# GLA score masks shipped as float32, staged in SBUF and converted to int8 on GpSimd; program construction moved into kernel()

A Trainium2 kernel in raw Bass, reviewed for correctness before it was run.

## The reference

~~~python
import math, functools
import jax, jax.numpy as jnp
from jax import lax
import numpy as np
D_MODEL = 1024
BATCH = 1
SEQ = 128
DEPTH = 2
DEC_BATCH = 1
DEC_SEQ = 512
PAST_LEN = 256
GRID_W = 64
N_EVEN = (DEPTH + 1) // 2
N_ODD = DEPTH // 2
MIX_W = D_MODEL
HALF_W = MIX_W // 2
H_A = 4
DV_A = HALF_W // H_A
DK_A = DV_A // 2
GATE_RANK = 16
GLA_TAU = 16.0
GLA_CHUNK = 64
HD_B = 128
H_B = HALF_W // HD_B
KV_B = H_B // 2
HY_W = HALF_W
FILT_EMB = 33
FILT_BANDS = (FILT_EMB - 1) // 2
FILT_HID = 64
HY_MIN_DECAY = math.log(1e-2) / 1.5
HY_MAX_DECAY = math.log(1e-2) / 0.3
H_D = 4
V_D = HALF_W // H_D
NOPE_D = V_D
ROPE_D = NOPE_D // 2
Q_RANK = D_MODEL // 4
KV_RANK = D_MODEL // 8
FFN_H = -(-8 * D_MODEL // (3 * 256)) * 256
ROPE_THETA = 10000.0
Q_BLOCK = 128
EPS = 1e-6
EVEN_SIZES = [H_A * DK_A, H_A * DK_A, H_A * DV_A, H_A * DV_A, GATE_RANK, GATE_RANK, H_B * HD_B, KV_B * HD_B, KV_B * HD_B]
EVEN_SPLITS = [int(s) for s in np.cumsum(EVEN_SIZES)[:-1]]
IN_EVEN = sum(EVEN_SIZES)
ODD_SIZES = [3 * HY_W, Q_RANK, KV_RANK, ROPE_D]
ODD_SPLITS = [int(s) for s in np.cumsum(ODD_SIZES)[:-1]]
IN_ODD = sum(ODD_SIZES)
kernel_name = 'hybrid_diffusion_prefix_trunk_step'
def rms_norm(x, eps=EPS):
    xf = x.astype(jnp.float32)
    return (xf * lax.rsqrt(jnp.mean(xf * xf, axis=-1, keepdims=True) + eps)).astype(x.dtype)
def modulate(x, shift, scale):
    return rms_norm(x) * (1.0 + scale) + shift
def adaln(cvec, w_mod_l, b_mod_l):
    m = jax.nn.silu(cvec) @ w_mod_l + b_mod_l
    return jnp.split(m[:, None, :], 6, axis=-1)
def axial_rope_tables(n_tokens, dim):
    rows = n_tokens // GRID_W
    row = jnp.broadcast_to(jnp.arange(rows, dtype=jnp.float32)[:, None], (rows, GRID_W)).reshape(n_tokens)
    col = jnp.broadcast_to(jnp.arange(GRID_W, dtype=jnp.float32)[None, :], (rows, GRID_W)).reshape(n_tokens)
    n_freq = dim // 4
    inv = ROPE_THETA ** (-jnp.arange(n_freq, dtype=jnp.float32) / n_freq)
    ang = jnp.concatenate([row[:, None] * inv, col[:, None] * inv], axis=-1)
    return jnp.cos(ang), jnp.sin(ang)
def apply_rope(x, cos, sin):
    x1, x2 = jnp.split(x, 2, axis=-1)
    c = cos[None, :, None, :]
    s = sin[None, :, None, :]
    return jnp.concatenate([x1 * c - x2 * s, x1 * s + x2 * c], axis=-1).astype(x.dtype)
def block_attention(q, k, v, scale):
    B, Lq, H, dq = q.shape
    G = k.shape[2]
    rep = H // G
    dv = v.shape[-1]
    nb = Lq // Q_BLOCK
    qb = q.reshape(B, nb, Q_BLOCK, G, rep, dq).transpose(1, 0, 2, 3, 4, 5)
    def attend(qi):
        s = jnp.einsum('bqgrd,bkgd->bgrqk', qi, k, preferred_element_type=jnp.float32) * scale
        p = jax.nn.softmax(s, axis=-1).astype(v.dtype)
        return jnp.einsum('bgrqk,bkge->bqgre', p, v)
    o = lax.map(attend, qb)
    return o.transpose(1, 0, 2, 3, 4, 5).reshape(B, Lq, H, dv)
def gla_chunked(q, k, v, log_a, s0):
    B, L, H, dk = q.shape
    dv = v.shape[-1]
    n_chunks = L // GLA_CHUNK
    def chunks(t):
        return t.astype(jnp.float32).reshape(B, n_chunks, GLA_CHUNK, H, t.shape[-1]).transpose(1, 0, 3, 2, 4)
    xs = (chunks(q * dk ** -0.5), chunks(k), chunks(v), chunks(log_a))
    causal = jnp.tril(jnp.ones((GLA_CHUNK, GLA_CHUNK), dtype=bool))[:, :, None]
    def step(state, inp):
        qc, kc, vc, ac = inp
        b = jnp.cumsum(ac, axis=2)
        diff = b[:, :, :, None, :] - b[:, :, None, :, :]
        decay = jnp.exp(jnp.where(causal, diff, -jnp.inf))
        scores = jnp.einsum('bhid,bhjd,bhijd->bhij', qc, kc, decay)
        o = jnp.einsum('bhij,bhje->bhie', scores, vc) + jnp.einsum('bhid,bhde->bhie', qc * jnp.exp(b), state)
        b_last = b[:, :, -1:, :]
        new_state = state * jnp.exp(b_last[:, :, 0, :])[..., None] + jnp.einsum('bhjd,bhje->bhde', kc * jnp.exp(b_last - b), vc)
        return new_state, o
    s_fin, o = lax.scan(step, s0.astype(jnp.float32), xs)
    return o.transpose(1, 0, 3, 2, 4).reshape(B, L, H, dv), s_fin
def short_conv3(x, w, b):
    xp = jnp.pad(x, ((0, 0), (1, 1), (0, 0)))
    return xp[:, :-2] * w[0] + xp[:, 1:-1] * w[1] + xp[:, 2:] * w[2] + b
def implicit_filters(n_tokens, wf1, bf1, freq, wf2, bf2, wf3):
    t = jnp.linspace(0.0, 1.0, n_tokens, dtype=jnp.float32)[:, None]
    w = 2.0 * math.pi * jnp.arange(n_tokens, dtype=jnp.float32)[:, None] / n_tokens
    f = jnp.linspace(1e-4, FILT_BANDS - 1, FILT_BANDS, dtype=jnp.float32)[None, :]
    z = jnp.concatenate([t, jnp.cos(f * w), -jnp.sin(f * w)], axis=-1).astype(wf1.dtype)
    hid = jnp.sin(freq * (z @ wf1 + bf1))
    hid = jnp.sin(freq * (hid @ wf2 + bf2))
    filt = (hid @ wf3).astype(jnp.float32)
    deltas = jnp.abs(jnp.linspace(HY_MIN_DECAY, HY_MAX_DECAY, HY_W, dtype=jnp.float32))
    decay = jnp.exp(-t * deltas)
    return filt * jnp.concatenate([decay, decay], axis=-1)
def long_conv_bidir(u, filt):
    L = u.shape[1]
    n = 2 * L
    h_f, h_b = jnp.split(filt, 2, axis=-1)
    g = jnp.concatenate([h_f, jnp.zeros((1, HY_W), jnp.float32), jnp.flip(h_b[1:], axis=0)], axis=0)
    G = jnp.fft.rfft(g, axis=0)
    U = jnp.fft.rfft(u.astype(jnp.float32), n=n, axis=1)
    y = jnp.fft.irfft(U * G[None], n=n, axis=1)[:, :L]
    return y.astype(u.dtype)
def swiglu(h, w_in, w_out):
    g, u = jnp.split(h @ w_in, 2, axis=-1)
    return (jax.nn.silu(g) * u) @ w_out
def even_mixer(h, w_in, w_gf, b_gf, w_gb, b_gb, g_norm, g_q, g_k, w_out, ctx=None, rope=None):
    B, L, _ = h.shape
    q_a, k_a, v_a, r_a, z_f, z_b, q_g, k_g, v_g = jnp.split(h @ w_in, EVEN_SPLITS, axis=-1)
    q_a = q_a.reshape(B, L, H_A, DK_A)
    k_a = k_a.reshape(B, L, H_A, DK_A)
    v_a = v_a.reshape(B, L, H_A, DV_A)
    log_f = (jax.nn.log_sigmoid((z_f @ w_gf + b_gf).astype(jnp.float32)) / GLA_TAU).reshape(B, L, H_A, DK_A)
    log_b = (jax.nn.log_sigmoid((z_b @ w_gb + b_gb).astype(jnp.float32)) / GLA_TAU).reshape(B, L, H_A, DK_A)
    if ctx is None:
        s_f0 = jnp.zeros((B, H_A, DK_A, DV_A), jnp.float32)
        s_b0 = jnp.zeros((B, H_A, DK_A, DV_A), jnp.float32)
    else:
        s_f0, s_b0 = ctx[0], ctx[1]
    o_fw, s_f = gla_chunked(q_a, k_a, v_a, log_f, s_f0)
    o_bw, s_b = gla_chunked(jnp.flip(q_a, 1), jnp.flip(k_a, 1), jnp.flip(v_a, 1), jnp.flip(log_b, 1), s_b0)
    o_bw = jnp.flip(o_bw, 1)
    o_a = (rms_norm(o_fw + o_bw) * g_norm).astype(h.dtype) * jax.nn.silu(r_a).reshape(B, L, H_A, DV_A)
    o_a = o_a.reshape(B, L, HALF_W)
    q_g = rms_norm(q_g.reshape(B, L, H_B, HD_B)) * g_q
    k_g = rms_norm(k_g.reshape(B, L, KV_B, HD_B)) * g_k
    v_g = v_g.reshape(B, L, KV_B, HD_B)
    if ctx is None:
        keys, vals = k_g, v_g
        new_state = (s_f, s_b, k_g, v_g)
    else:
        cos, sin = rope
        q_g = apply_rope(q_g, cos, sin)
        keys = jnp.concatenate([ctx[2].astype(h.dtype), apply_rope(k_g, cos, sin)], axis=1)
        vals = jnp.concatenate([ctx[3].astype(h.dtype), v_g], axis=1)
        new_state = None
    o_g = block_attention(q_g, keys, vals, HD_B ** -0.5).reshape(B, L, HALF_W)
    return jnp.concatenate([o_a, o_g], axis=-1) @ w_out, new_state
def odd_mixer(h, w_in, w_conv, b_conv, skip, wf1, bf1, freq, wf2, bf2, wf3, g_q, w_qb, g_kv, w_kvb, w_out, ctx=None, rope=None):
    B, L, _ = h.shape
    u_hy, cq, ckv, kpe = jnp.split(h @ w_in, ODD_SPLITS, axis=-1)
    x0, x1, v = jnp.split(short_conv3(u_hy, w_conv, b_conv), 3, axis=-1)
    filt = implicit_filters(L, wf1, bf1, freq, wf2, bf2, wf3)
    gv = x1 * v
    y_hy = x0 * (long_conv_bidir(gv, filt) + gv * skip)
    q = ((rms_norm(cq) * g_q) @ w_qb).reshape(B, L, H_D, NOPE_D + ROPE_D)
    q_nope, q_pe = jnp.split(q, [NOPE_D], axis=-1)
    ckv = rms_norm(ckv) * g_kv
    if ctx is None:
        ckv_all, kpe_all = ckv, kpe
        new_state = (ckv, kpe)
    else:
        cos, sin = rope
        q_pe = apply_rope(q_pe, cos, sin)
        kpe_lat = apply_rope(kpe[:, :, None, :], cos, sin)[:, :, 0, :]
        ckv_all = jnp.concatenate([ctx[0].astype(h.dtype), ckv], axis=1)
        kpe_all = jnp.concatenate([ctx[1].astype(h.dtype), kpe_lat], axis=1)
        new_state = None
    Lk = ckv_all.shape[1]
    kv = (ckv_all @ w_kvb).reshape(B, Lk, H_D, NOPE_D + V_D)
    k_nope, vals = jnp.split(kv, [NOPE_D], axis=-1)
    keys = jnp.concatenate([k_nope, jnp.broadcast_to(kpe_all[:, :, None, :], (B, Lk, H_D, ROPE_D))], axis=-1)
    qf = jnp.concatenate([q_nope, q_pe], axis=-1)
    o_d = block_attention(qf, keys, vals, (NOPE_D + ROPE_D) ** -0.5).reshape(B, L, HALF_W)
    return jnp.concatenate([y_hy, o_d], axis=-1) @ w_out, new_state
def setup_inputs(seed: int = 0) -> dict:
    key = jax.random.key(seed)
    ks = iter(jax.random.split(key, 64))
    def nrm(shape, scale):
        return jax.random.normal(next(ks), shape, jnp.float32) * scale
    def gain(shape):
        return 1.0 + nrm(shape, 0.05)
    d = D_MODEL
    return {
        'x_prompt': nrm((BATCH, SEQ, d), 1.0),
        'x_sample': nrm((DEC_BATCH, DEC_SEQ, d), 1.0),
        'state_gla_fwd': nrm((DEC_BATCH, N_EVEN, H_A, DK_A, DV_A), 0.5),
        'state_gla_bwd': nrm((DEC_BATCH, N_EVEN, H_A, DK_A, DV_A), 0.5),
        'cache_gqa_k': nrm((DEC_BATCH, N_EVEN, PAST_LEN, KV_B, HD_B), 1.0),
        'cache_gqa_v': nrm((DEC_BATCH, N_EVEN, PAST_LEN, KV_B, HD_B), 1.0),
        'cache_mla_ckv': nrm((DEC_BATCH, N_ODD, PAST_LEN, KV_RANK), 1.0),
        'cache_mla_kpe': nrm((DEC_BATCH, N_ODD, PAST_LEN, ROPE_D), 1.0),
        'c': nrm((DEC_BATCH, d), 1.0),
        'c_ctx': nrm((d,), 1.0),
        'w_mod': nrm((DEPTH, d, 6 * d), 0.5 * d ** -0.5),
        'b_mod': nrm((DEPTH, 6 * d), 0.02),
        'w_in_even': nrm((N_EVEN, d, IN_EVEN), d ** -0.5),
        'w_gla_gate_f': nrm((N_EVEN, GATE_RANK, H_A * DK_A), GATE_RANK ** -0.5),
        'b_gla_gate_f': nrm((N_EVEN, H_A * DK_A), 0.1),
        'w_gla_gate_b': nrm((N_EVEN, GATE_RANK, H_A * DK_A), GATE_RANK ** -0.5),
        'b_gla_gate_b': nrm((N_EVEN, H_A * DK_A), 0.1),
        'g_gla_norm': gain((N_EVEN, DV_A)),
        'g_gqa_q': gain((N_EVEN, HD_B)),
        'g_gqa_k': gain((N_EVEN, HD_B)),
        'w_out_even': nrm((N_EVEN, MIX_W, d), MIX_W ** -0.5),
        'w_in_odd': nrm((N_ODD, d, IN_ODD), d ** -0.5),
        'w_hy_conv': nrm((N_ODD, 3, 3 * HY_W), 3 ** -0.5),
        'b_hy_conv': nrm((N_ODD, 3 * HY_W), 0.02),
        'hy_skip': nrm((N_ODD, HY_W), 0.5),
        'w_filt1': nrm((N_ODD, FILT_EMB, FILT_HID), FILT_EMB ** -0.5),
        'b_filt1': nrm((N_ODD, FILT_HID), 0.02),
        'filt_freq': gain((N_ODD, FILT_HID)),
        'w_filt2': nrm((N_ODD, FILT_HID, FILT_HID), FILT_HID ** -0.5),
        'b_filt2': nrm((N_ODD, FILT_HID), 0.02),
        'w_filt3': nrm((N_ODD, FILT_HID, 2 * HY_W), 0.1 * FILT_HID ** -0.5),
        'g_mla_q': gain((N_ODD, Q_RANK)),
        'w_mla_qb': nrm((N_ODD, Q_RANK, H_D * (NOPE_D + ROPE_D)), Q_RANK ** -0.5),
        'g_mla_kv': gain((N_ODD, KV_RANK)),
        'w_mla_kvb': nrm((N_ODD, KV_RANK, H_D * (NOPE_D + V_D)), KV_RANK ** -0.5),
        'w_out_odd': nrm((N_ODD, MIX_W, d), MIX_W ** -0.5),
        'w_ffn_in': nrm((DEPTH, d, 2 * FFN_H), d ** -0.5),
        'w_ffn_out': nrm((DEPTH, FFN_H, d), FFN_H ** -0.5),
        'g_final': gain((d,)),
    }
def reference(x_prompt, x_sample, state_gla_fwd, state_gla_bwd, cache_gqa_k, cache_gqa_v, cache_mla_ckv, cache_mla_kpe,
              c, c_ctx, w_mod, b_mod, w_in_even, w_gla_gate_f, b_gla_gate_f, w_gla_gate_b, b_gla_gate_b, g_gla_norm,
              g_gqa_q, g_gqa_k, w_out_even, w_in_odd, w_hy_conv, b_hy_conv, hy_skip, w_filt1, b_filt1, filt_freq,
              w_filt2, b_filt2, w_filt3, g_mla_q, w_mla_qb, g_mla_kv, w_mla_kvb, w_out_odd, w_ffn_in, w_ffn_out, g_final):
    L_s = x_sample.shape[1]
    rope_b = axial_rope_tables(L_s, HD_B)
    rope_d = axial_rope_tables(L_s, ROPE_D)
    c_pre = c_ctx[None, :]
    xc, xs = x_prompt, x_sample
    st_gf, st_gb, st_k, st_v, st_ckv, st_kpe = [], [], [], [], [], []
    for i in range(DEPTH):
        mc = adaln(c_pre, w_mod[i], b_mod[i])
        ms = adaln(c, w_mod[i], b_mod[i])
        hc = modulate(xc, mc[0], mc[1])
        hs = modulate(xs, ms[0], ms[1])
        if i % 2 == 0:
            j = i // 2
            mixer = functools.partial(even_mixer, w_in=w_in_even[j], w_gf=w_gla_gate_f[j], b_gf=b_gla_gate_f[j],
                                      w_gb=w_gla_gate_b[j], b_gb=b_gla_gate_b[j], g_norm=g_gla_norm[j],
                                      g_q=g_gqa_q[j], g_k=g_gqa_k[j], w_out=w_out_even[j])
            oc, st = mixer(hc)
            os_, _ = mixer(hs, ctx=(state_gla_fwd[:, j], state_gla_bwd[:, j], cache_gqa_k[:, j], cache_gqa_v[:, j]), rope=rope_b)
            st_gf.append(st[0])
            st_gb.append(st[1])
            st_k.append(st[2])
            st_v.append(st[3])
        else:
            j = i // 2
            mixer = functools.partial(odd_mixer, w_in=w_in_odd[j], w_conv=w_hy_conv[j], b_conv=b_hy_conv[j],
                                      skip=hy_skip[j], wf1=w_filt1[j], bf1=b_filt1[j], freq=filt_freq[j],
                                      wf2=w_filt2[j], bf2=b_filt2[j], wf3=w_filt3[j], g_q=g_mla_q[j],
                                      w_qb=w_mla_qb[j], g_kv=g_mla_kv[j], w_kvb=w_mla_kvb[j], w_out=w_out_odd[j])
            oc, st = mixer(hc)
            os_, _ = mixer(hs, ctx=(cache_mla_ckv[:, j], cache_mla_kpe[:, j]), rope=rope_d)
            st_ckv.append(st[0])
            st_kpe.append(st[1])
        xc = xc + mc[2] * oc
        xs = xs + ms[2] * os_
        xc = xc + mc[5] * swiglu(modulate(xc, mc[3], mc[4]), w_ffn_in[i], w_ffn_out[i])
        xs = xs + ms[5] * swiglu(modulate(xs, ms[3], ms[4]), w_ffn_in[i], w_ffn_out[i])
    y_prompt = rms_norm(xc) * g_final
    y_sample = rms_norm(xs) * g_final
    new_state_gla_fwd = jnp.stack(st_gf, axis=1)
    new_state_gla_bwd = jnp.stack(st_gb, axis=1)
    new_cache_gqa_k = jnp.stack(st_k, axis=1)
    new_cache_gqa_v = jnp.stack(st_v, axis=1)
    new_cache_mla_ckv = jnp.stack(st_ckv, axis=1)
    new_cache_mla_kpe = jnp.stack(st_kpe, axis=1)
    return (y_prompt, y_sample, new_state_gla_fwd, new_state_gla_bwd, new_cache_gqa_k, new_cache_gqa_v, new_cache_mla_ckv, new_cache_mla_kpe)
_drawn_inputs = setup_inputs
def setup_inputs(seed=0):
    import zlib
    import numpy as np
    out = dict(_drawn_inputs(seed))
    spreads = {}
    factors = {'state_gla_fwd': 8.0,
     'state_gla_bwd': 8.0,
     'cache_gqa_k': 8.0,
     'cache_gqa_v': 6.712,
     'cache_mla_ckv': 8.0,
     'cache_mla_kpe': 8.0,
     'g_gla_norm': 8.0,
     'g_gqa_q': 8.0,
     'b_hy_conv': 8.0,
     'b_filt1': 8.0,
     'filt_freq': 8.0,
     'b_filt2': 8.0,
     'g_mla_q': 8.0}
    for name, (base, spread) in spreads.items():
        noise = np.random.default_rng([zlib.crc32(name.encode()), seed]).standard_normal(out[name].shape)
        drawn = base * np.exp(spread * noise) if base else spread * noise
        out[name] = __import__('jax').numpy.asarray(drawn.astype(out[name].dtype))
    for name, factor in factors.items():
        out[name] = (out[name] * factor).astype(out[name].dtype)
    return out
~~~

## The kernel before

This version passed the check below.

Parts that the change does not touch are left out, as marked.

~~~python
from contextlib import ExitStack
import math
import numpy as np
import concourse.bass as bass
from concourse import mybir
F32 = mybir.dt.float32
F32R = mybir.dt.float32r
I8 = mybir.dt.int8
ACT = mybir.ActivationFunctionType
ALU = mybir.AluOpType
AX = mybir.AxisListType
P = 128
D = 1024
KD = D // P
LS, LP = 512, 128
T = LS + LP
TT = T // P
T1 = 384
T2 = T - T1
PAST = 256
NKEY = PAST + T
H_A, DK, DV = 4, 64, 128
HP = H_A // 2
H_B, KV_B, HD = 4, 2, 128
H_D, NOPE, ROPE, V_D = 4, 128, 64, 128
FFN = 2816
NF = FFN // P
GROUPS = (8, 8, 6)
HY = 512
EPS = 1e-6
TAU = 16.0
GRID_W = 64
FILT_EMB = 33
LEVELS = (64, 32, 16, 8, 4, 2, 1)
NMASK = 2 * len(LEVELS) + 1
IN_EVEN = 2592
IN_ODD = 1984
NMOD = 24
SHIFT, SCALE, GATE = 0, 8, 16
def host_constants():
    f = np.float32
    c = {}
    c["c_ident"] = np.eye(P, dtype=f)
    k = np.arange(P)
    pb = np.zeros((P, P), f)
    pb[k, (k + 64) % 128] = 1
    pd = np.zeros((P, P), f)
    pd[k, (k // 64) * 64 + (k % 64 + 32) % 64] = 1
    c["c_perm"] = np.stack([pb, pd], 1)
    def rope(dim, reps):
        n = dim // 4
        row = (np.arange(LS) // GRID_W).astype(f)
        col = (np.arange(LS) % GRID_W).astype(f)
        inv = (f(10000.0) ** (-np.arange(n, dtype=f) / f(n))).astype(f)
        ang = np.concatenate([row[:, None] * inv, col[:, None] * inv], -1).astype(f)
        cs, sn = np.cos(ang).T, np.sin(ang).T
        return np.tile(np.concatenate([cs, cs]), (reps, 1)), np.tile(np.concatenate([-sn, sn]), (reps, 1))
    c["c_rope"] = np.stack([*rope(HD, 1), *rope(ROPE, 2)], 1).astype(f)
    m = np.zeros((P, NMASK, P), np.int8)
    j, i = np.meshgrid(k, k, indexing="ij")
    for n, h in enumerate(LEVELS):
        same = (j // (2 * h)) == (i // (2 * h))
        m[:, n] = same & (j % (2 * h) < h) & (i % (2 * h) >= h)
        m[:, len(LEVELS) + n] = m[:, n].T
    m[:, -1] = np.eye(P)
    c["c_masks"] = m
    def dft(L):
        n = 2 * L
        t, q = np.arange(L)[:, None], np.arange(L)[None, :]
        ang = 2 * np.pi * ((t * q) % n) / n
        fwd = np.concatenate([np.cos(ang), np.sin(ang)], 1)
        fwd[:, L] = (-1.0) ** np.arange(L)
        inv = fwd.T * (2.0 / n)
        inv[0] /= 2
        inv[L] /= 2
        return fwd.astype(f), inv.astype(f)
    c["c_dft"], c["c_idft"] = dft(LS)
    c["c_dft_p"], c["c_idft_p"] = dft(LP)
# ... lines 79 to 87 left out
    c["c_delta"] = np.abs(np.linspace(math.log(1e-2) / 1.5, math.log(1e-2) / 0.3, HY, dtype=f))[None, :]
    return c
VEC = {}
_row = 0
# ... lines 92 to 97 left out
NVEC = _row
U_EVEN = 0
N_EVEN_U = 11
def build_program(nc, i_, o_):
    ctx = ExitStack()
    with ctx:
        def sem(name):
            return ctx.enter_context(nc.semaphore(name))
        sb_at = {}
        place = [(nc.sbuf_base + 31) // 32 * 32]
        def sb(name, shape, dt=F32, at=None):
            size = int(np.prod(shape[1:])) * (1 if dt == I8 else 4)
            if at is None:
                at = place[0]
                place[0] = (at + size + 31) // 32 * 32
                assert place[0] <= nc.sbuf_usable_end, (name, place[0])
            sb_at[name] = at
            return nc.alloc_sbuf_tensor_at(name, shape, dt, offset=at)
        x = sb("x", [P, KD, T])
        hh_at = place[0]
# ... lines 118 to 139 left out
        def area(start, end):
            pos = [start]
            def take(name, shape, dt=F32):
                at = pos[0]
                t = sb(name, shape, dt, at=at)
                pos[0] = (at + int(np.prod(shape[1:])) * (1 if dt == I8 else 4) + 31) // 32 * 32
                assert pos[0] <= end, (name, pos[0] - end)
                return t
            return take
        ta = area(phase_at, phase_end)
        hidh = ta("hidh", [P, 8, T], F32R)
# ... lines 151 to 158 left out
        qa = ta("qa", [P, HP, T])
        ka = ta("ka", [P, HP, T])
        va = ta("va", [P, TT, H_A * DV])
        ra = ta("ra", [P, H_A, T])
        zz = ta("zz", [32, T])
        qg = ta("qg", [P, H_B, T])
        kg = ta("kg", [P, KV_B, NKEY])
        vg = ta("vg", [P, NKEY // P, KV_B * HD])
        ta = area(work_at, phase_at)
        wgate = ta("wgate", [32, 2, 256])
        masks = ta("masks", [P, NMASK, P], I8)
        cum = ta("cum", [P, 2, HP, T])
        dd = ta("dd", [P, 2, HP, T])
        mm_ = ta("mm", [P, 2, HP, T])
        qs = ta("qs", [P, 2, HP, T])
        kst = ta("kst", [P, 2, TT, P * HP])
        sct = ta("sct", [P, TT, H_A, P])
        mq = sb("mq", [P, 2, 2, HP, T], at=sb_at["qs"])
        scanm = sb("scanm", [P, HP, T], at=sb_at["dd"])
        st = sb("st", [P, 2, 4, HP, 2, DV], at=hh_at)
        stp = sb("stp", [P, 2, HP, DV], at=hh_at + 16384)
        ebl = sb("ebl", [P, 2, HP, TT], at=hh_at + 16384 + 2048)
        lga = sb("lga", [P, 2, HP, T], at=hlo_at)
        lgb = sb("lgb", [P, 2, HP, T], at=hlo_at + 10240)
        ta = area(work_at, phase_at)
        rope = ta("rope", [P, 2, LS])
        kcache = ta("kcache", [P, PAST // P, KV_B * HD])
        kout = ta("kout", [P, KV_B, HD])
        nsq = ta("nsq", [P, 2, T])
        nrs = ta("nrs", [P, 2, T])
        rot = ta("rot", [P, 2, LS])
        prob_at = 32768 + work_at
        ta = area(prob_at, phase_at)
        prob = ta("prob", [P, 2, PAST + LS])
        probt = ta("probt", [P, (PAST + LS) // P, LS])
        probp = ta("probp", [P, 2, LP])
        amax = ta("amax", [P, 20])
# ... lines 196 to 204 left out
        dftp = ta("dftp", [P, 2 * LP])
        ta = area(sb_at["modw0"], sb_at["modw1"])
        wf1 = ta("wf1", [FILT_EMB, 64])
        wf2 = ta("wf2", [64, 64])
        wf3 = ta("wf3", [64, 2 * HY])
        delta = ta("delta", [P, HY])
        negt = ta("negt", [P, TT])
        ta = area(sb_at["modw1"], phase_at)
        zf = ta("zf", [FILT_EMB, T])
        farg = ta("farg", [64, T])
        fk = ta("fk", [64, T])
        gcos = sb("gcos", [P, 4, HY], at=sb_at["modw0"])
        gsin = sb("gsin", [P, 4, HY], at=sb_at["modw1"])
        gnyq = sb("gnyq", [P, HY], at=phase_end // 32 * 32 - 8192)
        gp = sb("gp", [P, 3, HY], at=phase_end // 32 * 32 - 6144)
        UW = 644
        CW = UW - 3
# ... lines 222 to 229 left out
        ckout = ta("ckout", [P, P + ROPE])
        ta = area(phase_at, sb_at["cq"])
        gvt = ta("gvt", [P, TT, HY])
        spec = ta("spec", [P, 8, HY])
        specp = ta("specp", [P, 2, HY])
        ta = area(phase_at, sb_at["cq"])
        qn = ta("qn", [P, H_D, T])
        qp = ta("qp", [P, 2, T])
        kn = ta("kn", [P, H_D, NKEY])
        ta = area(work_at, sb_at["modw0"])
        x0c = ta("x0c", [P, 4, UW])
        x1c = ta("x1c", [P, 4, UW])
        gv = ta("gv", [P, 4, UW])
        idft = ta("idft", [P, 8, LS])
        idftp = ta("idftp", [P, 2, LP])
        dft2 = sb("dft2", [P, LS // P, 2 * LS], at=hh_at)
        dftp2 = sb("dftp2", [P, 2 * LP], at=hh_at + 16384)
        ta = area(work_at, prob_at)
        vm = ta("vm", [P, NKEY // P, H_D * V_D])
# ... lines 249 to 251 left out
        rot2 = ta("rot2", [P, 2, LS])
        yout = sb("yout", [P, TT, D], at=hh_at)
        ua = ctx.enter_context(nc.psum_tensor("ua", [P, 3, 512], F32))
        ub = ctx.enter_context(nc.psum_tensor("ub", [P, 3, 512], F32))
        pm = ctx.enter_context(nc.psum_tensor("pm", [P, 512], F32))
        pt = ctx.enter_context(nc.psum_tensor("pt", [P, 512], F32))
# ... lines 258 to 274 left out
        hmod = sem("h_modulated")
        h_hi = sem("h_high_ready")
        h_lo = sem("h_rest_ready")
        w_raw = [sem(f"weights_loaded{s}") for s in range(2)]
        w_up = [sem(f"up_weights_loaded{s}") for s in range(2)]
        w_hi = sem("weights_high_ready")
        w_lo = sem("weights_rest_ready")
        unit_done = sem("unit_multiplied")
        unit_free = [sem(f"unit_evacuated{s}") for s in range(2)]
        m_w = [sem(f"mod_weights_loaded{s}") for s in range(2)]
        m_mm = sem("mod_multiplied")
        m_row = sem("mod_rows_copied")
        m_t = sem("mod_transposed")
        m_red = sem("mod_reduced")
        dve_step = sem("dve_step")
        act_step = sem("act_step")
        cache_ld = sem("caches_loaded")
        gla_ld = sem("gla_loaded")
        st_ld = sem("states_loaded")
        gate_mm = sem("gates_multiplied")
        gate_x = sem("gates_copied")
        gate_l = sem("gates_log")
        lvl_d = sem("level_differences")
        lvl_e = sem("level_exponentials")
        lvl_m = sem("level_products")
        sc_mm = sem("scores_multiplied")
        sc_cp = sem("scores_copied")
        st_d = sem("state_differences")
        st_e = sem("state_exponentials")
        st_q = sem("state_queries")
        ks_t = sem("state_keys_transposed")
        ks_c = sem("state_keys_copied")
        kv_mm = sem("state_products")
        kv_up = sem("state_updated")
        o_mm = sem("gla_out_multiplied")
        o_sq = sem("gla_out_squared")
        o_ss = sem("gla_out_summed")
# ... lines 312 to 392 left out
        N_FFN_U = sum(GROUPS) + KD * len(GROUPS)
        U_ODD = U_FFN0 + N_FFN_U
        U_OUT1 = U_ODD + 8
        U_FFN1 = U_OUT1 + KD
        U_END = U_FFN1 + N_FFN_U
        JOBS = [(h, b) for h in range(4) for b in range(4)] + [(h, 4) for h in range(4)]
        def last_of_run(n):
            return n % 4 == 3 or n >= 16
        def run_of(n):
            return n // 4 if n < 16 else n - 12
        def pairs(eng, n, body, peel_first=False):
            first = 0
            if peel_first:
                body(0, False)
                first = 1
            with eng.Fori(first, n // 2 - 1) as i:
                body(i, False)
            body(n // 2 - 1, True)
        def modcol(layer, tile, v):
            return mod[:, layer, tile, v:v + 1]
        bctx = ExitStack()
        block = bctx.enter_context(nc.Block())
        def wcols(w, c0, n, kt=KD):
            return w[:, c0:c0 + n].rearrange("(k p) n -> p k n", p=P)
        EVEN_COLS = [(1536, 128), (0, 256), (256, 256), (512, 256), (768, 256), (1024, 256), (1280, 256),
                     (1568, 256), (1824, 256), (2080, 256), (2336, 256)]
        ODD_COLS = [(0, 256), (256, 256), (512, 256), (768, 256), (1024, 256), (1280, 256), (1536, 256), (1792, 256)]
        Z_U, QA_U, KA_U, VA_U, RA_U, QG_U, KG_U, VG_U = 0, 1, 2, 3, 5, 7, 9, 10
        @block.sync
        def _(sp):
# ... lines 423 to 440 left out
            sp.dma_start(perm[:, :, :], i_["c_perm"]).then_inc(s_const, 16)
            def mod_load(layer, m, s, wait=True):
                if wait:
                    sp.wait_ge(m_mm, 24 * layer + m - 1)
                src = i_["w_mod"][layer, :, bass.ds(m * 256, 256)].rearrange("(k p) n -> p k n", p=P)
                sp.dma_start(modw[s][:, :].rearrange("p (k n) -> p k n", k=KD), src).then_inc(m_w[s], 16)
            mod_load(0, 0, 0, False)
            mod_load(0, 1, 1, False)
            with sp.Fori(1, NMOD // 2) as i:
                for s in range(2):
                    mod_load(0, 2 * i + s, s)
            def w_load(u, s, src, kt, n, wait=True):
                if wait:
                    sp.wait_ge(w_lo, u - 1)
                sp.dma_start(raw[s][:, 0:kt * n].rearrange("p (k n) -> p k n", k=kt), src).then_inc(w_raw[s], 16)
            for n, (c0, w) in enumerate(EVEN_COLS):
                w_load(n, n % 2, wcols(i_["w_in_even"][0], c0, w), KD, w, n >= 2)
            sp.wait_ge(unit_done, N_EVEN_U)
            sp.dma_start(masks[:, :, :], i_["c_masks"]).then_inc(gla_ld, 16)
            sp.wait_ge(s_zero, 2)
            sp.dma_start(wgate[0:16, 0, :], i_["w_gla_gate_f"][0]).then_inc(gla_ld, 16)
            sp.dma_start(wgate[16:32, 1, :], i_["w_gla_gate_b"][0]).then_inc(gla_ld, 16)
            sp.wait_ge(s_zero, 3)
            for d, name in enumerate(("state_gla_fwd", "state_gla_bwd")):
                for a in range(2):
                    src = i_[name][0, 0].rearrange("(g a) k v -> a k g v", a=2)[a]
                    sp.dma_start(st[64 * a:64 * a + 64, d, 3 * d, :, a], src).then_inc(st_ld, 16)
            for d in range(2):
                sp.wait_ge(kv_up, 7 + d)
                for a in range(2):
                    dst = o_[2 + d][0, 0].rearrange("(g a) k v -> a k g v", a=2)[a]
                    sp.dma_start(dst, stp[64 * a:64 * a + 64, d]).then_inc(out_st, 16)
            sp.dma_start(vg[:, 0:PAST // P, :], i_["cache_gqa_v"][0, 0].rearrange("(t p) g c -> p t (g c)", p=P)
                         ).then_inc(cache_ld, 16)
            sp.wait_ge(o_fr, TT)
            sp.dma_start(kcache[:, :, :], i_["cache_gqa_k"][0, 0].rearrange("(t p) g c -> p t (g c)", p=P)
                         ).then_inc(qk_ld, 16)
            sp.dma_start(rope[:, :, :], i_["c_rope"][:, 0:2]).then_inc(qk_ld, 16)
            sp.wait_ge(unit_free[0], 6)
            sp.dma_start(o_[5][0, 0].rearrange("t g c -> t (g c)"), vg[:, NKEY // P - 1, :]).then_inc(out_st, 16)
            sp.wait_ge(kv_c, 1)
# ... lines 482 to 558 left out
            out_loads(U_OUT1, i_["w_out_odd"][0], KD)
            ffn_loads(1, U_FFN1, False)
            for t in range(TT):
                sp.wait_ge(fin_c, KD)
                dst = o_[1][0, t * P:(t + 1) * P] if t < LS // P else o_[0][0]
                sp.dma_start(dst, yout[:, t, :]).then_inc(out_st, 16)
            sp.wait_ge(out_st, 16 * (8 + TT))
        @block.gpsimd
        def _(pool):
            pool.memset(vrow[:, :], 0.0)
            pool.memset(brow[:, :], 0.0).then_inc(s_zero, 1)
            pool.memset(ones[:, :], 1.0).then_inc(s_ones, 1)
            pool.memset(sc[:, :, :], 0.0).then_inc(s_ones, 1)
            pool.wait_ge(unit_done, N_EVEN_U)
            pool.memset(wgate[:, :, :], 0.0).then_inc(s_zero, 1)
            pool.memset(scanm[:, :, :], 1.0).then_inc(s_ones, 1)
            pool.wait_ge(s_ones, 3)
            pool.memset(scanm[:, :, :].rearrange("p g (c t) -> p (g c) t", t=P)[:, :, 0:1], 0.0).then_inc(s_ones, 1)
            for d in range(2):
                ins = pool.memset(st[:, d, 3 * d], 0.0)
            ins.then_inc(s_zero, 1)
            pool.memset(mm_[:, :, :, :], 0.0)
            pool.memset(mq[:, :, :, :, :], 0.0).then_inc(s_ones, 1)
            pool.wait_ge(g_ok, 1)
            for c in (0, LS + 1, UW - 2):
                pool.memset(uh[:, :, c:c + 1], 0.0)
            pool.memset(kpz[:, :, :], 0.0).then_inc(pads, 1)
        @block.tensor
        def _(pe):
            pe.wait_ge(s_vec, 16 * 18)
            pe.transpose(pt[:, 0:P], vrow[:, :], ident[:, :])
            pe.transpose(pt[:, P:2 * P], brow[:, :], ident[:, :]).then_inc(vec_t, 1)
            for k in range(KD):
                if k >= 2:
                    pe.wait_ge(xt_c, k - 1)
                for t in range(TT):
                    if k == 0:
                        pe.wait_ge(s_x[t], 16)
                    dst = sets[k % 2][:, t // 3, (t % 3) * P:(t % 3 + 1) * P]
                    ins = pe.transpose(dst, xin[:, t, k * P:(k + 1) * P], ident[:, :])
                ins.then_inc(xt_t, 1)
            def mod_mm_at(n, half, s, first=False):
                pe.wait_ge(m_w[s], 16 * half + 16)
                if not first:
# ... lines 603 to 608 left out
                ins.then_inc(m_mm, 1)
            def mod_tr(n, first=False):
                pe.wait_ge(m_row, n + 1)
                if not first:
# ... lines 613 to 617 left out
            for s in range(2):
                mod_mm_at(s, 0, s, first=s == 0)
                mod_tr(s, first=s == 0)
            with pe.Fori(1, NMOD // 2) as i:
                for s in range(2):
                    mod_mm_at(2 * i + s, i, s)
# ... lines 624 to 630 left out
            def three(dst, wh, wl, xh, xl, first, last):
                pe.matmul(dst, wh, xh, start=first, stop=False)
                pe.matmul(dst, wh, xl, start=False, stop=False)
                return pe.matmul(dst, wl, xh, start=False, stop=last)
            def unit(u, s, kt, n, xh, xl, ready=None, turned=False):
                pe.wait_ge(w_lo, u + 1)
                if not (isinstance(u, int) and u < 2):
                    pe.wait_ge(unit_free[s], u // 2 if isinstance(u, int) else 0)
                wh = whi[s][:, 0:kt * n].rearrange("p (k n) -> p k n", k=kt)
# ... lines 640 to 644 left out
                        for k in range(kt):
                            ins = three(dst, xh[:, k, tok], xl[:, k, tok], wh[:, k, :], wl[:, k, :],
                                        k == 0, k == kt - 1)
                else:
                    for j in range(n // P):
                        for k in range(kt):
                            if ready and j == 0:
                                pe.wait_ge(ready[0], ready[1] + k + 1)
                            cols = slice(j * P, (j + 1) * P)
                            three(sets[s][:, j, 0:T1], wh[:, k, cols], wl[:, k, cols],
                                  xh[:, k, 0:T1], xl[:, k, 0:T1], k == 0, k == kt - 1)
                            ins = three(sets[s][:, 2, j * T2:(j + 1) * T2], wh[:, k, cols], wl[:, k, cols],
                                        xh[:, k, T1:T], xl[:, k, T1:T], k == 0, k == kt - 1)
                ins.then_inc(unit_done, 1)
            norm_sum(0)
            for n, (c0, w) in enumerate(EVEN_COLS):
                unit(n, n % 2, KD, w, hhi, hlo, ready=(h_lo, 0) if n == 0 else None,
                     turned=n in (VA_U, VA_U + 1, VG_U))
            pe.wait_ge(gla_ld, 48)
            pe.wait_ge(unit_free[0], 6)
            pe.wait_ge(unit_free[1], 5)
            for n in range(4):
                d, g = n // 2, n % 2
                if n >= 2:
                    pe.wait_ge(gate_x, n - 1)
                for a, (t0, t1) in enumerate(((0, T1), (T1, T))):
                    ins = pe.matmul(sets[n % 2][:, a, 0:t1 - t0], wgate[:, d, g * P:(g + 1) * P], zz[:, t0:t1],
                                    start=True, stop=True)
                ins.then_inc(gate_mm, 1)
            pe.wait_ge(gate_x, 4)
            for r in range(NMASK):
                pe.wait_ge(lvl_m, r + 1)
                for c in range(TT):
                    n = r * TT + c
                    if n >= 8:
                        pe.wait_ge(sc_cp, n - 7)
                    tok = slice(c * P, (c + 1) * P)
                    for g in range(HP):
                        lhs = mm_[:, r % 2, g, tok] if r < NMASK - 1 else ka[:, g, tok]
                        ins = pe.matmul(banks[n % 8][:, g * 256:(g + 1) * 256], lhs, mq[:, r % 2, :, g, tok],
                                        start=True, stop=True)
                    ins.then_inc(sc_mm, 1)
            n = 0
            pe.wait_ge(sc_cp, NMASK * TT)
            for d in range(2):
                pe.wait_ge(st_q, 2 * d + 2)
# ... lines 691 to 700 left out
            for n, (d, c) in enumerate(order):
                for g in range(HP):
                    ins = pe.matmul(banks[n][:, g * 256:(g + 1) * 256], kst[:, d, c, g * P:(g + 1) * P],
                                    va[:, c, g * 256:(g + 1) * 256], start=True, stop=True)
                ins.then_inc(kv_mm, 1)
            pe.wait_ge(kv_up, 8)
            for c in range(TT):
                for h in range(H_A):
# ... lines 709 to 711 left out
                    if c < TT - 1:
                        for d in range(2):
                            ins = pe.matmul(dst, st[:, d, c, h // 2, h % 2, :],
                                            qs[:, d, h // 2, c * P:(c + 1) * P], start=False, stop=d == 1)
                ins.then_inc(o_mm, 1)
            for c in range(TT):
# ... lines 718 to 722 left out
            def two_runs(n):
                return sets[n % 2][:, 0, 0:T1], sets[n % 2][:, 1, 0:T2]
            pe.wait_ge(qk_ld, 32)
            pe.wait_ge(o_fr, TT)
# ... lines 727 to 747 left out
            def attention(layer, q_of, k_of, v_of):
                J, R = 20 * layer, 8 * layer
# ... lines 750 to 787 left out
                for n in range(len(JOBS) + 1):
                    if n < len(JOBS):
                        turn(n)
                    if n + 2 < len(JOBS):
                        scores(n + 2)
                    if n >= 1 and last_of_run(n - 1):
                        values(n - 1)
            pe.wait_ge(r_ok, 6)
            pe.wait_ge(cache_ld, 16)
            pe.wait_ge(kv_c, 1)
            attention(0, lambda h, t: [qg[:, h, t]], lambda h, t: [kg[:, h // 2, t]],
                      lambda h, t: vg[:, t, (h // 2) * HD:(h // 2 + 1) * HD])
            def ring_unit(u, hf, s, kt, n, xh, xl, ready=None, halves=False):
                pe.wait_ge(w_lo, u + 1)
                pe.wait_ge(unit_free[s], hf)
                for j in range(n // P):
                    for k in range(kt):
                        if ready and j == 0:
                            pe.wait_ge(ready[0], ready[1] + k + 1)
                        c = j * kt * P + k * P if halves else k * n + j * P
# ... lines 808 to 812 left out
            def out_units(u0, kt, xh, xl, ready=None):
                def body(i, last):
                    for j in range(2):
                        first = isinstance(i, int) and i == 0 and j == 0
                        ring_unit(u0 + 2 * i + j, (u0 + j) // 2 + i, (u0 + j) % 2, kt, P, xh, xl,
                                  ready if first else None)
                pairs(pe, KD, body, peel_first=True)
            def ffn_units(layer, q, u0, with_mod):
# ... lines 821 to 828 left out
                for gn in GROUPS:
                    def body(i, last):
                        for j in range(2):
                            first = t0 == 0 and isinstance(i, int) and i == 0 and j == 0
                            ring_unit(u0 + 2 * i + j, (u0 + j) // 2 + i, (u0 + j) % 2, KD, 256, hhi, hlo,
                                      (h_lo, KD * q) if first else None, halves=True)
# ... lines 835 to 838 left out
                    pairs(pe, gn, body, peel_first=t0 == 0)
                    if with_mod and t0 + gn == NF:
                        mod_tr(2 * NMOD - 1)
                    u0 += gn
# ... lines 843 to 980 left out
        def _(act):
# ... lines 982 to 1043 left out
            for r in range(NMASK - 1):
# ... lines 1045 to 1050 left out
                act.activation(v[:, :, kside], v[:, :, kside], ACT.Exp, scale=-1.0 / TAU).then_inc(lvl_e, 1)
            act.wait_ge(lvl_m, NMASK - 1)
            act.wait_ge(sc_mm, (NMASK - 2) * TT)
            for a in range(2):
                rows = slice(64 * a, 64 * a + 64)
                ins = act.activation(mq[rows, (NMASK - 1) % 2, a], qa[rows, :, :], ACT.Copy, scale=2.0)
            ins.then_inc(lvl_m, 1)
            act.wait_ge(sc_mm, NMASK * TT)
            for d in range(2):
                act.wait_ge(st_d, d + 1)
# ... lines 1061 to 1065 left out
            df = dd[:, :, :, :].rearrange("p a g t -> p (a g t)")
            act.wait_ge(sc_cp, NMASK * TT)
            for c in range(TT):
                act.wait_ge(o_mm, c + 1)
# ... lines 1070 to 1088 left out
            def attention(layer, scale):
                J, R = 20 * layer, 8 * layer
# ... lines 1091 to 1123 left out
            def ahead(u0, i, j, width, last, nxt, up=None):
                if last and j == 1:
                    if nxt is None:
                        return
                    width, up = nxt
                ring_high(u0 + 2 * i + j + 1, (u0 + j + 1) // 2 + i, (u0 + j + 1) % 2, width, up)
# ... lines 1130 to 1273 left out
        def _(dve):
# ... lines 1275 to 1296 left out
            def mod_row(n):
                dve.wait_ge(m_mm, n + 1)
                if not (isinstance(n, int) and n == 0):
                    dve.wait_ge(m_t, n)
                dve.tensor_copy(modrow[:, :], pm[:, 0:256]).then_inc(m_row, 1)
# ... lines 1302 to 1306 left out
            for s in range(2):
                mod_row(s)
                mod_reduce(0, s, s)
            with dve.Fori(1, NMOD // 2) as i:
                for s in range(2):
                    mod_row(2 * i + s)
# ... lines 1313 to 1390 left out
                if r == 0:
                    dve.wait_ge(s_ones, 5)
                m_, e_ = split(mm_[:, r % 2]), split(dd[:, r % 2])
                for a in range(2):
                    rows = slice(64 * a, 64 * a + 64)
                    dve.tensor_tensor(split(mq[rows, r % 2, a])[:, :, qside], split(qa[rows, :, :])[:, :, qside],
                                      split(dd[rows, r % 2])[:, :, qside], ALU.mult)
                dve.tensor_tensor(m_[:, :, kside], split(ka[:, :, :])[:, :, kside], e_[:, :, kside],
                                  ALU.mult).then_inc(lvl_m, 1)
            level_diff(0)
            for r in range(NMASK):
                if r + 1 < NMASK - 1:
                    level_diff(r + 1)
                if r < NMASK - 1:
                    level_prod(r)
                for c in range(TT):
                    if r == 0:
                        continue
                    n = (r - 1) * TT + c
                    dve.wait_ge(sc_mm, n + 1)
                    if r - 1 >= 1:
                        dve.wait_ge(sc_cp, n + 1 - TT)
                    dve.copy_predicated(sct[:, c], masks[:, r - 1:r, :].to_broadcast([P, H_A, P]),
                                        banks[n % 8].rearrange("p (h t) -> p h t", h=H_A)).then_inc(sc_cp, 1)
            for c in range(TT):
                n = (NMASK - 1) * TT + c
                dve.wait_ge(sc_mm, n + 1)
                dve.wait_ge(sc_cp, n + 1 - TT)
                dve.copy_predicated(sct[:, c], masks[:, NMASK - 1:NMASK, :].to_broadcast([P, H_A, P]),
                                    banks[n % 8].rearrange("p (h t) -> p h t", h=H_A)).then_inc(sc_cp, 1)
            for d in range(2):
                v = cum[:, d].rearrange("p g (c t) -> p (g c) t", t=P)
                e = P - 1 if d == 0 else 0
                dve.tensor_tensor(dd[:, d].rearrange("p g (c t) -> p (g c) t", t=P), v,
                                  v[:, :, e:e + 1].to_broadcast([P, HP * TT, P]), ALU.subtract).then_inc(st_d, 1)
            for d in range(2):
                dve.wait_ge(st_e, d + 1)
                dve.tensor_tensor(dd[:, d], dd[:, d], ka[:, :, :], ALU.mult).then_inc(st_q, 1)
                dve.tensor_tensor(qs[:, d], qs[:, d], qa[:, :, :], ALU.mult).then_inc(st_q, 1)
            for n in range(2 * TT):
                dve.wait_ge(ks_t, n + 1)
                dve.tensor_copy(kst[:, n // TT, n % TT], banks[n % 8][:, 0:256]).then_inc(ks_c, 1)
            order = [(0, 0), (1, 3), (0, 1), (1, 2), (0, 2), (1, 1), (0, 4), (1, 4)]
            for n, (d, c) in enumerate(order):
# ... lines 1435 to 1474 left out
            def two_runs(n):
                return sets[n % 2][:, 0, 0:T1], sets[n % 2][:, 1, 0:T2]
            def head_norms(base, n_tiles, dim, apply):
                for n in range(n_tiles + 1):
# ... lines 1479 to 1489 left out
            def gqa_apply(n):
                t = qg[:, n] if n < H_B else kg[:, n - H_B, PAST:NKEY]
                g = VEC["g_gqa_q"] if n < H_B else VEC["g_gqa_k"]
                return dve.scalar_tensor_tensor(t, t, vecs[:, g:g + 1], nrs[:, n % 2], ALU.mult, ALU.mult)
            head_norms(0, 6, HD, gqa_apply)
            def rotate(base, n, t, cs, sn, swapped):
# ... lines 1496 to 1505 left out
            def attention(layer, scale):
                J, R = 20 * layer, 8 * layer
# ... lines 1508 to 1515 left out
                for n in range(len(JOBS) + 3):
# ... lines 1517 to 1525 left out
                    if 0 <= m < len(JOBS):
                        b = JOBS[m][1]
                        dve.wait_ge(at_t, J + m + 1)
                        if b < 4:
                            if m >= 4 and m % 4 == 0:
                                dve.wait_ge(at_pv, R + m // 4)
                            dve.tensor_copy(probt[:, 0:4, b * P:(b + 1) * P],
# ... lines 1533 to 1537 left out
                    m = n - 2
                    if 0 <= m < len(JOBS) and last_of_run(m):
                        h, b = JOBS[m]
                        r = run_of(m)
# ... lines 1542 to 1546 left out
            def ahead(u0, i, j, width, last, nxt):
                if last and j == 1:
                    if nxt is None:
                        return
                    width = nxt
                w_rest(u0 + 2 * i + j + 1, (u0 + j + 1) % 2, width)
            x_count = [0]
            def one(t):
                return t.rearrange("p a t -> p (a t)")
            def out_stage(layer, half, u0, width, nxt, q=None):
                if q is not None:
# ... lines 1558 to 1582 left out
            def ffn_stage(layer, q, u0, nxt, with_mod):
# ... lines 1584 to 1589 left out
                for gn in GROUPS:
# ... lines 1591 to 1608 left out
                    pairs(dve, gn, body)
                    if with_mod and t0 + gn == NF:
                        mod_reduce(1, 2 * NMOD - 1, NMOD - 1)
                        mod_finish(1)
# ... lines 1613 to 1620 left out
            TWO_PI = (6.28125, 0.00193500518798828125, 2 * math.pi - 6.28125 - 0.00193500518798828125)
            ROUND = 12582912.0
# ... lines 1623 to 1679 left out
            for n in range(8):
                c, b = n // 2, n % 2
                dve.wait_ge(y_mm, n + 1)
                tok, at = (slice(0, LS), 0) if b == 0 else (slice(LS, T), LS + 1)
                w = tok.stop - tok.start
                sk = vecs[:, VEC["hy_skip"] + c:VEC["hy_skip"] + c + 1]
                t_ = tmp[:, n % 2, 0:w]
                dve.wait_ge(c_ok, 12)
                after(dve.scalar_tensor_tensor(t_, gv[:, c, at:at + w], sk, banks[n][:, 0:w], ALU.mult, ALU.add))
                dve.tensor_tensor(t_, t_, x0c[:, c, at:at + w], ALU.mult).then_inc(y_f, 1)
                dve.wait_ge(y_hi, n + 1)
                dve.tensor_tensor(hlo[:, c, tok], t_, hhi[:, c, tok].bitcast(F32), ALU.subtract).then_inc(y_lo, 1)
# ... lines 1692 to 1729 left out
            out_stage(1, 0, U_OUT1, 1024, 2048, 3)
            ffn_stage(1, 3, U_FFN1, None, False)
            dve.wait_ge(ssq_sum, 5)
            dve.tensor_scalar(rstd[:, 0:T1], pm[:, 0:T1], 1.0 / D, EPS, ALU.mult, ALU.add)
            after(dve.tensor_scalar(rstd[:, T1:T], pt[:, 0:T2], 1.0 / D, EPS, ALU.mult, ALU.add))
            dve.reciprocal(rstd[:, :], rstd[:, :]).then_inc(rs_inv, 1)
            dve.wait_ge(rs_ready, 5)
            for k in range(KD):
                if k >= 2:
                    dve.wait_ge(fin_t, k - 1)
                g = vecs[:, VEC["g_final"] + k:VEC["g_final"] + k + 1]
                dve.scalar_tensor_tensor(tmp[:, k % 2], x[:, k], g, rstd[:, :], ALU.mult, ALU.mult).then_inc(fin_y, 1)
        bctx.close()
_INS = ['x_prompt', 'x_sample', 'state_gla_fwd', 'state_gla_bwd', 'cache_gqa_k', 'cache_gqa_v', 'cache_mla_ckv',
        'cache_mla_kpe', 'c', 'c_ctx', 'w_mod', 'b_mod', 'w_in_even', 'w_gla_gate_f', 'b_gla_gate_f', 'w_gla_gate_b',
        'b_gla_gate_b', 'g_gla_norm', 'g_gqa_q', 'g_gqa_k', 'w_out_even', 'w_in_odd', 'w_hy_conv', 'b_hy_conv',
        'hy_skip', 'w_filt1', 'b_filt1', 'filt_freq', 'w_filt2', 'b_filt2', 'w_filt3', 'g_mla_q', 'w_mla_qb',
        'g_mla_kv', 'w_mla_kvb', 'w_out_odd', 'w_ffn_in', 'w_ffn_out', 'g_final']
_OUTS = [(1, LP, D), (1, LS, D), (1, 1, H_A, DK, DV), (1, 1, H_A, DK, DV), (1, 1, LP, KV_B, HD),
         (1, 1, LP, KV_B, HD), (1, 1, LP, 128), (1, 1, LP, ROPE)]
def lay_out(inputs):
    from concourse import bacc
    nc = bacc.Bacc("TRN2", target_bir_lowering=False, num_devices=1)
    arrays, ins, outs = {}, {}, []
    for name, a in [(n, np.ascontiguousarray(inputs[n])) for n in _INS] + list(host_constants().items()):
        arrays[f"in_{name}"] = a
        ins[name] = nc.dram_tensor(f"in_{name}", a.shape, mybir.dt.from_np(a.dtype), kind="ExternalInput").ap()
    for n, shape in enumerate(_OUTS):
        outs.append(nc.dram_tensor(f"out_{n}", shape, F32, kind="ExternalOutput").ap())
    build_program(nc, ins, outs)
    return nc, arrays
def kernel(**inputs):
    from concourse.bass_utils import run_bass_kernel_spmd
    nc, arrays = lay_out(inputs)
    r = run_bass_kernel_spmd(nc, [arrays], core_ids=[0])
    return tuple(r.results[0][f"out_{n}"] for n in range(len(_OUTS)))
~~~

## The change

The host now produces the intra-chunk score masks as float32, so every kernel input has one dtype. The sync engine loads them into a staging tile `masksf` laid over `kst`, which is not needed until the state phase, and GpSimd casts them into the int8 `masks` tile used by the predicated copies. Two new semaphores carry the handoff: `mask_ld` for load to cast, and `mask_ok` for cast to the first masked copy. The program object is now created in `kernel()` and passed to `lay_out`.

~~~diff
--- before.py
+++ after.py
@@ -55,9 +55,9 @@
         ang = np.concatenate([row[:, None] * inv, col[:, None] * inv], -1).astype(f)
         cs, sn = np.cos(ang).T, np.sin(ang).T
         return np.tile(np.concatenate([cs, cs]), (reps, 1)), np.tile(np.concatenate([-sn, sn]), (reps, 1))
     c["c_rope"] = np.stack([*rope(HD, 1), *rope(ROPE, 2)], 1).astype(f)
-    m = np.zeros((P, NMASK, P), np.int8)
+    m = np.zeros((P, NMASK, P), f)
     j, i = np.meshgrid(k, k, indexing="ij")
     for n, h in enumerate(LEVELS):
         same = (j // (2 * h)) == (i // (2 * h))
         m[:, n] = same & (j % (2 * h) < h) & (i % (2 * h) >= h)
@@ -173,8 +173,9 @@
         qs = ta("qs", [P, 2, HP, T])
         kst = ta("kst", [P, 2, TT, P * HP])
         sct = ta("sct", [P, TT, H_A, P])
         mq = sb("mq", [P, 2, 2, HP, T], at=sb_at["qs"])
+        masksf = sb("masksf", [P, NMASK, P], at=sb_at["kst"])
         scanm = sb("scanm", [P, HP, T], at=sb_at["dd"])
         st = sb("st", [P, 2, 4, HP, 2, DV], at=hh_at)
         stp = sb("stp", [P, 2, HP, DV], at=hh_at + 16384)
         ebl = sb("ebl", [P, 2, HP, TT], at=hh_at + 16384 + 2048)
@@ -289,8 +290,10 @@
         dve_step = sem("dve_step")
         act_step = sem("act_step")
         cache_ld = sem("caches_loaded")
         gla_ld = sem("gla_loaded")
+        mask_ld = sem("masks_loaded")
+        mask_ok = sem("masks_ready")
         st_ld = sem("states_loaded")
         gate_mm = sem("gates_multiplied")
         gate_x = sem("gates_copied")
         gate_l = sem("gates_log")
@@ -455,12 +458,12 @@
                 sp.dma_start(raw[s][:, 0:kt * n].rearrange("p (k n) -> p k n", k=kt), src).then_inc(w_raw[s], 16)
             for n, (c0, w) in enumerate(EVEN_COLS):
                 w_load(n, n % 2, wcols(i_["w_in_even"][0], c0, w), KD, w, n >= 2)
             sp.wait_ge(unit_done, N_EVEN_U)
-            sp.dma_start(masks[:, :, :], i_["c_masks"]).then_inc(gla_ld, 16)
             sp.wait_ge(s_zero, 2)
             sp.dma_start(wgate[0:16, 0, :], i_["w_gla_gate_f"][0]).then_inc(gla_ld, 16)
             sp.dma_start(wgate[16:32, 1, :], i_["w_gla_gate_b"][0]).then_inc(gla_ld, 16)
+            sp.dma_start(masksf[:, :, :], i_["c_masks"]).then_inc(mask_ld, 16)
             sp.wait_ge(s_zero, 3)
             for d, name in enumerate(("state_gla_fwd", "state_gla_bwd")):
                 for a in range(2):
                     src = i_[name][0, 0].rearrange("(g a) k v -> a k g v", a=2)[a]
@@ -578,8 +581,10 @@
                 ins = pool.memset(st[:, d, 3 * d], 0.0)
             ins.then_inc(s_zero, 1)
             pool.memset(mm_[:, :, :, :], 0.0)
             pool.memset(mq[:, :, :, :, :], 0.0).then_inc(s_ones, 1)
+            pool.wait_ge(mask_ld, 16)
+            pool.tensor_copy(masks[:, :, :], masksf[:, :, :]).then_inc(mask_ok, 1)
             pool.wait_ge(g_ok, 1)
             for c in (0, LS + 1, UW - 2):
                 pool.memset(uh[:, :, c:c + 1], 0.0)
             pool.memset(kpz[:, :, :], 0.0).then_inc(pads, 1)
@@ -659,9 +664,9 @@
             norm_sum(0)
             for n, (c0, w) in enumerate(EVEN_COLS):
                 unit(n, n % 2, KD, w, hhi, hlo, ready=(h_lo, 0) if n == 0 else None,
                      turned=n in (VA_U, VA_U + 1, VG_U))
-            pe.wait_ge(gla_ld, 48)
+            pe.wait_ge(gla_ld, 32)
             pe.wait_ge(unit_free[0], 6)
             pe.wait_ge(unit_free[1], 5)
             for n in range(4):
                 d, g = n // 2, n % 2
@@ -1405,8 +1410,10 @@
                     level_prod(r)
                 for c in range(TT):
                     if r == 0:
                         continue
+                    if r == 1 and c == 0:
+                        dve.wait_ge(mask_ok, 1)
                     n = (r - 1) * TT + c
                     dve.wait_ge(sc_mm, n + 1)
                     if r - 1 >= 1:
                         dve.wait_ge(sc_cp, n + 1 - TT)
@@ -1746,20 +1753,20 @@
         'hy_skip', 'w_filt1', 'b_filt1', 'filt_freq', 'w_filt2', 'b_filt2', 'w_filt3', 'g_mla_q', 'w_mla_qb',
         'g_mla_kv', 'w_mla_kvb', 'w_out_odd', 'w_ffn_in', 'w_ffn_out', 'g_final']
 _OUTS = [(1, LP, D), (1, LS, D), (1, 1, H_A, DK, DV), (1, 1, H_A, DK, DV), (1, 1, LP, KV_B, HD),
          (1, 1, LP, KV_B, HD), (1, 1, LP, 128), (1, 1, LP, ROPE)]
-def lay_out(inputs):
-    from concourse import bacc
-    nc = bacc.Bacc("TRN2", target_bir_lowering=False, num_devices=1)
+def lay_out(nc, inputs):
     arrays, ins, outs = {}, {}, []
     for name, a in [(n, np.ascontiguousarray(inputs[n])) for n in _INS] + list(host_constants().items()):
         arrays[f"in_{name}"] = a
         ins[name] = nc.dram_tensor(f"in_{name}", a.shape, mybir.dt.from_np(a.dtype), kind="ExternalInput").ap()
     for n, shape in enumerate(_OUTS):
         outs.append(nc.dram_tensor(f"out_{n}", shape, F32, kind="ExternalOutput").ap())
     build_program(nc, ins, outs)
-    return nc, arrays
+    return arrays
 def kernel(**inputs):
-    from concourse.bass_utils import run_bass_kernel_spmd
-    nc, arrays = lay_out(inputs)
-    r = run_bass_kernel_spmd(nc, [arrays], core_ids=[0])
+    import concourse.bacc as _bacc
+    from concourse.bass_utils import run_bass_kernel_spmd as _run
+    nc = _bacc.Bacc("TRN2", target_bir_lowering=False, num_devices=1)
+    arrays = lay_out(nc, inputs)
+    r = _run(nc, [arrays], core_ids=[0])
     return tuple(r.results[0][f"out_{n}"] for n in range(len(_OUTS)))
~~~

## The check

The check is the build for the chip, then a run in the instruction-level simulator with its race detector on. The run must end, and the outputs must be finite and agree with the reference within bounds. The ways it can end:

A. it passes
B. a data race: two accesses to the same memory (SBUF, PSUM or DRAM) that nothing orders, a PSUM bank conflict among them
C. a semaphore race: a wait that different increments can meet, or an increment or clear that is not ordered with a wait and can change what the wait sees
D. deadlock or hang: instructions wait on each other for ever, whether the build finds the cycle, the simulator stops, or the run times out
E. NaN or inf turns up in an output or on the way
F. wrong values: finite, but they differ from the reference by more than the check allows
G. a read of memory that was never written or still holds another tile's data, or an access out of bounds
H. the build refuses the kernel: no space, an operand or instruction that the hardware rules do not allow, or a check of the builder such as low-precision accumulation
I. the chip stops the program with an error

## The review, before the run

**Placement of the staging tile (least trusted).** `masksf` has 15·128·4 = 7680 bytes per partition at `sb_at["kst"]`. `kst` has 2·5·256·4 = 10240 bytes, so the tile fits inside it. `kst` is not idle there, though. `mq = sb("mq", [P, 2, 2, HP, T], at=sb_at["qs"])` takes 2·2·2·640·4 = 20480 bytes, while `qs` takes 2·2·640·4 = 10240. `qs` and `kst` are consecutive and 10240 is a multiple of 32. So `mq[:, 0]` lies on `qs` and `mq[:, 1]` lies exactly on `kst`. `masksf` therefore covers the first 1920 of the 2560 floats of `mq[:, 1]`.

**Load against memset.** SP issues the `masksf` DMA after `sp.wait_ge(s_zero, 2)`, which proves only that the `wgate` memset is done. Pool then continues through `scanm`, `st`, `mm_` and `pool.memset(mq[:, :, :, :, :], 0.0)`. `pool.wait_ge(mask_ld, 16)` comes after that memset, so it protects only the cast. SP waits on nothing that the `mq` memset signals, since `s_ones` reaches 5 there and SP does not consult it before this load. Two unordered writes hit the same 7680 bytes. By rough count the memsets take several microseconds, as does a load of about 1 MB, so they also overlap in time.

**Cast against level products.** At r = 1, DVE runs `level_prod(r)` before the new `dve.wait_ge(mask_ok, 1)`. That product writes `mq[rows, 1, a]`, the staging bytes. The visible wait on Pool in `level_prod` is `s_ones` 5 at r == 0, which fires before the cast. So `pool.tensor_copy(masks, masksf)` can read while DVE overwrites its source. PE's r = 1 matmuls read the same bytes.

**Values if the timing were lucky.** `mq` needs zeros in the rows of the other head: DVE writes only `rows` of half `a`, and PE contracts all 128 partitions. A load landing after the memset leaves mask ones in `mq[:, 1, 0]` and `mq[:, 1, 1, 0]`, so odd levels mix heads. A load landing before it gives zero masks. Neither order gives the right result.

**kst itself.** DVE writes `kst` long after it has waited on `mask_ok`, so the later `kst` copies are ordered behind the cast. This use is safe.

**masks tile.** Pool writes it after `mask_ld`, which follows `unit_done` at `N_EVEN_U`. Every `copy_predicated` follows the `mask_ok` wait in DVE's program order. Safe.

**Counts.** `gla_ld` now has two loads, 32 in all, and PE waits for 32. `mask_ld` has one increment of 16 and one wait. `mask_ok` has one increment and one wait. Dropping the masks from PE's wait is correct, because DVE now waits directly.

**Deadlock.** SP reaches the mask load without needing the cast. Pool signals `s_zero` 3 before waiting on `mask_ld`. The later `g_ok` wait is only delayed. No cycle appears.

**Dtypes and build.** The boolean assignment into a float32 array is fine. The cast produces exact 0 and 1, done on chip rather than in an HWDGE load, which cannot cast. GpSimd touches only SBUF here. Overlapping fixed offsets are already used throughout. Moving the `Bacc` construction changes nothing on the device.

**Numerics and bounds.** Nothing else changes, and `masksf` stays inside allocated space.

The race detector should report either the DMA write against the `mq` memset, or the Pool read against the DVE write, before any comparison of outputs.

Chances: A 3%, B 88%, C 1%, D 1%, E 1%, F 4%, G 1%, H 1%, I 0%.

Forecast: B

## The result

The version failed with a data race.

~~~text
RaceCondition: Single-core race (core 0)
WRITE(mq_95) without proper synchronization with prior op WRITE(masksf_96) that updates masks_loaded to 16, but this WRITE only waited on masks_loaded >= 0. The prior op is SDMA packets on HWDGE queue of SP (qSPDynamicHW) engines 0,1,2,3,4,5,6,7,8,9,10,11,12,13,14,15 (#61 on engine 0).
Prior Instruction I-240 :  SP DMACopy out=[dt.float32@masksf_96_set:[[1920, 128], [1, 1920]]] in=[dt.float32@in_c_masks_set:[[1920, 128], [1, 1920]]] queue=qSPDynamicHW mode=Copy oob_is_err=True cce_op=AluOpType.bypass single_packet=False ant_dge_precooked=True  update:S[masks_loaded]+=16
Current Instruction I-918 :  PL Memset out=[dt.float32@mq_95_set:[[5120, 128], [1, 5120]]] mode=Const constant=0  update:S[ones_set]++1
~~~

## The repair

A later version passed the same check. Against the failing version:

~~~diff
--- before.py
+++ after.py
@@ -168,19 +168,19 @@
         wgate = ta("wgate", [32, 2, 256])
         masks = ta("masks", [P, NMASK, P], I8)
         cum = ta("cum", [P, 2, HP, T])
         dd = ta("dd", [P, 2, HP, T])
         mm_ = ta("mm", [P, 2, HP, T])
         qs = ta("qs", [P, 2, HP, T])
         kst = ta("kst", [P, 2, TT, P * HP])
         sct = ta("sct", [P, TT, H_A, P])
         mq = sb("mq", [P, 2, 2, HP, T], at=sb_at["qs"])
-        masksf = sb("masksf", [P, NMASK, P], at=sb_at["kst"])
+        masksf = sb("masksf", [P, NMASK, P], at=sb_at["sct"])
         scanm = sb("scanm", [P, HP, T], at=sb_at["dd"])
         st = sb("st", [P, 2, 4, HP, 2, DV], at=hh_at)
         stp = sb("stp", [P, 2, HP, DV], at=hh_at + 16384)
         ebl = sb("ebl", [P, 2, HP, TT], at=hh_at + 16384 + 2048)
         lga = sb("lga", [P, 2, HP, T], at=hlo_at)
         lgb = sb("lgb", [P, 2, HP, T], at=hlo_at + 10240)
         ta = area(work_at, phase_at)
         rope = ta("rope", [P, 2, LS])
         kcache = ta("kcache", [P, PAST // P, KV_B * HD])
~~~

## Why

The fault is the place chosen for the staging tile: `masksf = sb("masksf", [P, NMASK, P], at=sb_at["kst"])`. The bytes of `kst` are already lent to another tile by the line above it: `mq = sb("mq", [P, 2, 2, HP, T], at=sb_at["qs"])`.

The sizes show it. Per partition, `qs` is 2·2·640·4 = 10240 bytes and `kst` is 2·5·256·4 = 10240 bytes. `mq` is 2·2·2·640·4 = 20480 bytes, or 5120 floats, which is the `[[5120, 128], [1, 5120]]` of the message. 10240 is a multiple of 32, so `mq` covers exactly `qs` plus `kst`, and `mq[:, 1]` is `kst`. `masksf` is 15·128 = 1920 floats, all of them inside `mq[:, 1]`.

Two writers reach these bytes.

- SP issues the mask load after `sp.wait_ge(s_zero, 2)`. The second `s_zero` increment comes from the `wgate` memset.
- Pool goes on from that memset to `scanm`, `st`, `mm_` and then `pool.memset(mq[:, :, :, :, :], 0.0)`. Only after that does it run `pool.wait_ge(mask_ld, 16)`.

So the memset has waited on no value of `mask_ld`, and the load has waited on no increment of the memset. The detector says the first half directly: the write to `mq_95` "only waited on masks_loaded >= 0" while the prior write to `masksf_96` brings that semaphore to 16.

By the code there is a second race on the same bytes, which the run did not reach. At r = 1 DVE calls `level_prod(1)`, which writes `mq[rows, r % 2, a]` with r % 2 = 1. That is before the only wait on `mask_ok` in the change, so Pool's cast may still be reading `masksf`.

The repair changes one line: `at=sb_at["kst"]` becomes `at=sb_at["sct"]`. `sct` follows `kst` in the same `take` sequence, so it begins where `mq` ends. Its 5·4·128·4 = 10240 bytes hold the 7680 of `masksf`.

The shown writers of `sct` are DVE's `copy_predicated` calls. All of them stand behind `dve.wait_ge(mask_ok, 1)`, which fires when the cast has finished reading. Neither race has shared bytes left, so this is a cure and not a silenced check.

Mask values left in `sct` do no harm. The seven levels, their transposes and the diagonal together select every (j, i) pair, so each element of `sct` is overwritten before use.

The float32 host masks, the `gla_ld` count of 32 and the move of the `Bacc` construction play no part. They are unchanged in the version that passed.

Two things stay open. The values the failing version would have produced were not run. The earlier tenants of the `sct` bytes stand partly in lines left out, so their safety rests on the passing check.

## On a chip

Yes, by the code the result would be wrong on a chip: mask values that land before the memset are zeroed, and those that land after it leave mask ones in `mq[:, 1]`, in rows that must be zero for the other head. The Trainium skill page "Trainium Architecture — The Big Picture" says engines run in parallel, synchronise only through semaphores, and that unsynchronised access to the same memory is a real hazard. No chip run is shown.

## The review in hindsight

The review was right. The deciding step was to refuse the idea that `kst` is idle until the state phase and to compute the extent of the tile placed over its neighbour: "So `mq[:, 0]` lies on `qs` and `mq[:, 1]` lies exactly on `kst`."

It then set the position of each wait against the memset. It noted that `pool.wait_ge(mask_ld, 16)` stands after the memset and that SP's wait on `s_zero` proves only the `wgate` memset. That is the pair the detector named.

Its second race, the cast against `level_prod(1)`, follows from the code as well, but the run stopped at the first report and neither confirms nor denies it. Its estimate that the memsets and the load overlap in time was a guess and was not needed, because the missing order alone is the fault.

## What to carry to other kernels

When a new tile is placed over an old one by address, list every tile whose byte range overlaps any byte of the new tile, including tiles that start at a neighbour and run past its end. The name in `at=` does not show them.

For each overlapping tile, memsets included, find the wait that orders its accesses against the new tile's load and its last read. A wait placed after a write in program order does not protect that write.

When choosing a staging home, check that the host tile's first write waits on the staging tile's last reader, as `sct` does here through `mask_ok`. Check also that the earlier users of those bytes are finished before the load, and that nothing reads what the staging tile leaves behind.
